# A change to a kernel

A Trainium2 kernel in Tile. Each change is traced through the code before it is run; then its result is given, and at the end why.

## The inputs

From the reference program:

~~~python
D_MODEL = 1024
BATCH = 1
SEQ = 256
DEPTH = 2
BLOCK = 128
EPS = 1e-6
NEG = -1e30
MLA_HEADS = 8
MLA_Q_RANK = 256
MLA_KV_RANK = 128
MLA_NOPE = 64
MLA_ROPE = 32
MLA_V = 64
MLA_WIDTH = MLA_HEADS * MLA_V
ROPE_THETA = 10000.0
SWA_HEADS = 8
SWA_KV_HEADS = 2
SWA_GROUP = SWA_HEADS // SWA_KV_HEADS
SWA_HEAD_DIM = 64
SWA_WINDOW = 128
SWA_WIDTH = SWA_HEADS * SWA_HEAD_DIM
SWA_KV_WIDTH = SWA_KV_HEADS * SWA_HEAD_DIM
DIFF_HEADS = 4
DIFF_HEAD_DIM = 64
DIFF_WIDTH = DIFF_HEADS * 2 * DIFF_HEAD_DIM
REL_BUCKETS = 32
REL_MAX_DIST = 128
REL_HEADS = SWA_HEADS + DIFF_HEADS
N_BRANCH = 3
IN_SPLITS = (MLA_Q_RANK, MLA_KV_RANK, MLA_ROPE, MLA_WIDTH,
             SWA_WIDTH, SWA_KV_WIDTH, SWA_KV_WIDTH, SWA_WIDTH,
             DIFF_WIDTH, DIFF_WIDTH, DIFF_WIDTH, DIFF_WIDTH,
             N_BRANCH * D_MODEL)
IN_COLS = sum(IN_SPLITS)
N_EVEN = (DEPTH + 1) // 2
N_ODD = DEPTH // 2
LRU_WIDTH = D_MODEL // 2
LRU_BLOCKS = 8
LRU_BLOCK = LRU_WIDTH // LRU_BLOCKS
TOP_K = 2
def setup_inputs(seed=0):
    out = dict(first_inputs(seed))
    for name, value in second_inputs(seed + 1).items():
        if name != "x":
            out[name + "_2"] = value
    return out
def setup_inputs(seed=0):
    import zlib
    import numpy as np
    out = dict(_drawn_inputs(seed))
    spreads = {}
    factors = {'g_q': 4.65,
     'sink': 8.0,
     'norm_mix_2': 2.936,
     'norm_ffn_2': 2.77,
     'norm_final_2': 8.11,
     'ev_ga_b_2': 8.0,
     'ev_gx_b_2': 8.0,
     'ev_f_b_2': 15.131,
     'od_gate_b_2': 5.156,
     'od_head_norm_2': 4.667}
    for name, (base, spread) in spreads.items():
        noise = np.random.default_rng([zlib.crc32(name.encode()), seed]).standard_normal(out[name].shape)
        drawn = base * np.exp(spread * noise) if base else spread * noise
        out[name] = __import__('jax').numpy.asarray(drawn.astype(out[name].dtype))
    for name, factor in factors.items():
        out[name] = (out[name] * factor).astype(out[name].dtype)
    return out
~~~

## The kernel

This version passes the check below. Parts that the changes do not touch are left out, as marked.

~~~python
import math
from contextlib import ExitStack
import concourse.bass as bass
import concourse.tile as tile
from concourse import mybir
F32 = mybir.dt.float32
F32R = mybir.dt.float32r
U32 = mybir.dt.uint32
I32 = mybir.dt.int32
AF = mybir.ActivationFunctionType
OP = mybir.AluOpType
AX = mybir.AxisListType
PSUM = bass.MemoryType.PSUM
DRAM = bass.MemoryType.DRAM
EPS = 1e-6
NEG = -1e30
D = 1024
T = 2
# ... lines 19 to 23 left out
def _span(a, b):
    return list(range(a, b))
# ... lines 26 to 32 left out
def _ukv_cols(part):
    c = []
    for h in range(8):
        c += _span(h * 128 + part * 64, h * 128 + part * 64 + 64)
    return c
def layouts():
    L = {}
    def wide(key, idx, rows, c0, c1, n=512):
        return [((key, i), idx, rows, _span(c0 + i * n, min(c0 + i * n + n, c1)))
                for i in range(-(-(c1 - c0) // n))]
    def cut(key, idx, rows, cols, n):
        return [((key, i), idx, rows, cols[i * n:i * n + n]) for i in range(len(cols) // n)]
# ... lines 45 to 52 stand in the diff
        + cut((l, "qb"), (l,), R, _swa_q_cols(), 128)
        + cut((l, "kb"), (l,), R, _span(1440, 1568), 128)
        + cut((l, "vb"), (l,), R, _span(1568, 1696), 128)
        + wide((l, "zb"), (l,), R, 1696, 2208)
        + cut((l, "qc"), (l,), R, _span(2208, 2720), 128)
        + cut((l, "kc"), (l,), R, _span(2720, 3232), 128)
        + wide((l, "vc"), (l,), R, 3232, 3744)
        + wide((l, "zc"), (l,), R, 3744, 4256)
        + wide((l, "g"), (l,), R, 4256, 7328)))
    L["w_uq"] = two(lambda l: wide((l, "uq"), (l,), _span(0, 256), 0, 768, 384))
# ... lines 63 to 65 left out
        L[w] = two(lambda l: wide((l, "wo", b), (l,), _span(0, 512), 0, 1024))
# ... lines 67 to 89 left out
        at = 0
# ... lines 91 to 101 left out
CST = [("ident", 128), ("upper", 128), ("ones", 128), ("lower_s", 128), ("upper_s", 128),
       ("zeros", 128), ("causal", 128), ("iota", 128), ("chunk", 128), ("cos", 128), ("sin", 128), ("rev8", 16)]
def table(fields):
    at, out = 0, {}
# ... lines 106 to 136 left out
    cst = np.concatenate([c[n].astype(f) for n, _ in CST], 1)
# ... lines 138 to 143 left out
    hot = np.zeros((32, 512), f)
    hot[bucket, np.arange(511)] = 1
    far = np.zeros((12, 512), f)
# ... lines 147 to 202 left out
OFF = offsets()
# ... lines 204 to 206 left out
class Gen:
    def __init__(self, tc, A, ctx):
        self.tc, self.nc, self.A, self.ctx = tc, tc.nc, A, ctx
        nc = self.nc
        self.cp = ctx.enter_context(tc.tile_pool(name="keep", bufs=1))
        self.pp = ctx.enter_context(tc.tile_pool(name="ps", bufs=2, space=PSUM))
        cp = self.cp
        self.x = [cp.tile([128, D], F32, name="x%d" % t) for t in range(T)]
        self.cst = cp.tile([128, table(CST)[1]], F32, name="cst")
        self.cols = cp.tile([128, table(COLS)[1]], F32, name="cols")
# ... lines 217 to 228 stand in the diff
        self.xp = ctx.enter_context(tc.tile_pool(name="fm", bufs=1))
        self.sp = ctx.enter_context(tc.tile_pool(name="small", bufs=2))
# ... lines 231 to 236 stand in the diff
    def col(self, n, i=0, w=1):
        a = BF_COLS[n][0] + i
        return self.cols[:, a:a + w]
# ... lines 240 to 250 stand in the diff
        return self.pp.tile([128, 512], F32, name="sb", tag="sb", bufs=2)
    def mb(self):
        return self.pp.tile([128, 512], F32, name="mb", tag="mb", bufs=2)
    def fetch(self, src, n):
        i = self.fetched % sum(r[2] for r in self.rings)
        self.fetched += 1
        for pool, name, bufs in self.rings:
            if i < bufs:
                break
            i -= bufs
        r = pool.tile([128, self.unit], F32, name=name, tag=name, bufs=bufs)
        self.nc.sync.dma_start(r[:, :n], src)
        return r
    def split(self, raw, n):
        nc = self.nc
        h = self.wp.tile([128, self.unit], F32R, name="wh", tag="wh", bufs=self.nparts)
        lo = self.wp.tile([128, self.unit], F32R, name="wl", tag="wl", bufs=self.nparts)
# ... lines 268 to 270 left out
    def flat(self, w, at, per, n):
        a = self.A[w]
        return bass.AP(tensor=a.tensor, offset=a.offset + at, ap=[[per, 128], [1, n]])
    def part(self, w, key, k0, kk):
        at, nk, n = OFF[w, key]
        h, lo = self.split(self.fetch(self.flat(w, at + k0 * n, nk * n, kk * n), kk * n), kk * n)
# ... lines 277 to 280 left out
        mm(ps, ah, bh, start=start, stop=False)
        mm(ps, ah, bl, start=False, stop=False)
        mm(ps, al, bh, start=False, stop=stop)
    def ts(self, w, key, fm, ks=None, outs=None, first=True, last=True, t_outer=False):
        at, nk, n = OFF[w, key]
# ... lines 286 to 305 left out
    def ws(self, w, key, out, xh, xl, nk=8, cols=None, part=None):
        h, lo = part or self.part(w, key, 0, nk)
# ... lines 308 to 320 left out
    def rstd(self, sp, ss, scale, eps):
        v = sp.tile([128, ss.shape[1]], F32, name="var")
        self.nc.vector.tensor_scalar(v, ss, scale, eps, op0=OP.mult, op1=OP.add)
        return self.power(sp, v, [128, ss.shape[1]])
    def to_fm(self, src, nb, dh, dl, scale=None, b0=0):
        nc = self.nc
        for b in range(0, nb, 4):
            m = min(4, nb - b)
            ps = self.mb().rearrange("p (b c) -> p b c", c=128)
            for i in range(m):
                nc.tensor.transpose(ps[:, i, :], src[:, (b + i) * 128:(b + i + 1) * 128], self.ident)
            h, lo = dh[:, b0 + b:b0 + b + m, :], dl[:, b0 + b:b0 + b + m, :]
            if scale is None:
                nc.scalar.activation(h, ps[:, :m, :], AF.Copy)
                nc.vector.tensor_sub(lo, ps[:, :m, :], h.bitcast(F32))
            else:
                for i, j, s in scale(b, m):
                    nc.scalar.activation(h[:, i:j, :], ps[:, i:j, :], AF.Copy, scale=s)
                    nc.vector.scalar_tensor_tensor(lo[:, i:j, :], ps[:, i:j, :], s,
                                                   h[:, i:j, :].bitcast(F32),
                                                   op0=OP.mult, op1=OP.subtract)
    def new_fm(self):
# ... lines 343 to 370 stand in the diff
        self.ca = cp.tile([128, 8], F32, name="ca")
        c = self.col("c", 0, 8)
# ... lines 373 to 389 stand in the diff
        nc.scalar.dma_start(
            bass.AP(tensor=d.tensor, offset=d.offset,
                    ap=[[128 * (SKEW + 1), 12], [SKEW + 1, 128], [1, 512]]),
            tb[:, None, :].to_broadcast([12, 128, 512]))
    def bias(self, pool, h, t):
        b = pool.tile([128, 2, 256], F32, name="bias", bufs=3)
        d = self.skew
        self.nc.sync.dma_start(b, bass.AP(
# ... lines 398 to 432 stand in the diff
        nc.scalar.activation(s, ps, AF.Tanh, scale=0.5)
        nc.vector.scalar_tensor_tensor(s, s, 1.0, ps, op0=OP.add, op1=OP.mult)
        return s
    def exp_rows(self, p, src, nm, sums):
        for i in range(len(sums)):
            self.nc.scalar.activation(p[:, i, :], src[:, i, :], AF.Exp, bias=nm[:, i:i + 1],
                                      accum_out=sums[i])
    def p_fm(self, p, nh, nk=2):
        nc = self.nc
        ps = self.mb()[:, :nh * nk * 128].rearrange("p (h k q) -> p h k q", k=nk, q=128)
# ... lines 443 to 461 left out
    def mla_in(self, l):
        nc, ap = self.nc, self.ap
# ... lines 464 to 470 stand in the diff
            tok = slice(t * 128, t * 128 + 128)
            ss = self.sp.tile([128, 2], F32, name="ss")
            j = self.sp.tile([128, 512], F32, name="junk", bufs=1)
            nc.scalar.activation(j[:, :256], ps[:, :256], AF.Square, accum_out=ss[:, 0:1])
            nc.scalar.activation(j[:, 256:384], ps[:, 256:384], AF.Square, accum_out=ss[:, 1:2])
            v = self.sp.tile([128, 2], F32, name="var")
            nc.vector.tensor_scalar(v[:, 0:1], ss[:, 0:1], 1.0 / 256, EPS, op0=OP.mult, op1=OP.add)
            nc.vector.tensor_scalar(v[:, 1:2], ss[:, 1:2], 1.0 / 128, EPS, op0=OP.mult, op1=OP.add)
# ... lines 479 to 483 left out
            pt = self.mb().rearrange("p (b c) -> p b c", c=128)
# ... lines 485 to 495 left out
    def rope(self, dst, src, t, scaled, n):
        nc, ap = self.nc, self.ap
        ca, sa = self.c("cos"), self.c("sin")
# ... lines 499 to 501 left out
        def tab(x, i, j):
# ... lines 503 to 507 left out
    def mla_up(self, l):
        nc, mp, ap = self.nc, self.mp, self.ap
# ... lines 510 to 521 left out
        for t in range(T):
            qt = mp.tile([128, 8, 128], F32, name="qT", bufs=2)
            for g in range(2):
                pt = self.mb().rearrange("p (b c) -> p b c", c=128)
# ... lines 526 to 531 left out
        for b in range(2):
            ps = self.mm().rearrange("p (b c) -> p b c", c=256)
            for i in range(2):
                c = (2 * b + i) * 128
                self.ws(None, None, ps[:, i, :], kh, kl, 1, slice(c, c + 128), part)
            kt = self.kT[b].rearrange("p (b two) c -> p b two c", two=2)
            nc.scalar.activation(kt[0:64, :, 0, :], ps[0:64], AF.Copy)
# ... lines 539 to 543 left out
        for t in range(T):
            v = mp.tile([128, 512], F32, name="v", bufs=3)
# ... lines 546 to 553 stand in the diff
        oh, ol = self.branch_out()
        for t in range(T):
            sums = mp.tile([128, 8], F32, name="sums")
            op = self.mb()
            for hp in range(4):
                sp = self.sb().rearrange("p (i k) -> p i k", k=256)
                for i in range(2):
                    h = 2 * hp + i
                    nc.tensor.matmul(sp[:, i, :], self.qT[t][:96, h, :],
# ... lines 563 to 569 stand in the diff
                    h = 2 * hp + i
                    for k in range(2):
# ... lines 572 to 575 left out
            s = slice(t * 128, t * 128 + 128)
            self.to_fm(ob, 4, oh[:, :, s], ol[:, :, s])
        return oh, ol
    def silz(self, l, which):
        return [self.silu2(ps) for ps in self.ts("w_in", ((l, which), 0), self.fmx)]
    def heads_fm(self, w, key, nb, name, scale, bufs):
        out = self.mp.tile([128, nb, 256], F32, name=name, bufs=bufs)
        for b in range(0, nb, 2):
            m = min(2, nb - b)
            ps = self.mm().rearrange("p (b c) -> p b c", c=256)
            for i in range(m):
                self.ws(w, (key, b + i), ps[:, i, :], self.xh, self.xl)
            self.nc.scalar.activation(out[:, b:b + m, :], ps[:, :m, :], AF.Copy, scale=scale)
        return out
# ... lines 590 to 596 stand in the diff
            v = mp.tile([128, 512], F32, name="v", bufs=3)
            nc.scalar.activation(v[:, :128], outs[t], AF.Copy)
            self.v.append(v)
    def add_max(self, dst, ps, bias, first, m):
        self.nc.vector.tensor_tensor_reduce(dst, ps, bias, 1.0, first, OP.add, OP.max, m)
    def swa(self, l, sil):
        nc, mp = self.nc, self.mp
        sink = self.br("sink%d" % l)
        oh, ol = self.branch_out()
        for t in range(T):
# ... lines 607 to 609 left out
            op = self.mb()
            for j in range(2):
                for g in range(2):
# ... lines 613 to 619 stand in the diff
                                         self.qT[gs, 2 * j + i, t * 128:t * 128 + 128],
                                         self.kT[gs, 0, :], start=True, stop=True)
# ... lines 622 to 640 left out
            s = slice(t * 128, t * 128 + 128)
            self.to_fm(ob, 4, oh[:, :, s], ol[:, :, s])
        return oh, ol
# ... lines 644 to 650 stand in the diff
            v = mp.tile([128, 512], F32, name="v", bufs=3)
            nc.scalar.activation(v, outs[t], AF.Copy)
            self.v.append(v)
    def diff(self, l, sil):
        nc, mp = self.nc, self.mp
# ... lines 656 to 668 left out
        oh, ol = self.branch_out()
        for t in range(T):
            sums = mp.tile([128, 2, 4], F32, name="sumd")
            op = self.mb()
            for j in range(2):
                bias = self.bias(self.bp, 8 + 2 * j, t)
                ps, pc = [], []
                for c in range(2):
                    sp = self.sb().rearrange("p (i k) -> p i k", k=256)
                    cs = slice(c * 64, c * 64 + 64)
                    for i in range(2):
                        nc.tensor.matmul(sp[:, i, :], self.qT[cs, 2 * j + i, t * 128:t * 128 + 128],
# ... lines 681 to 687 stand in the diff
                    n = mp.tile([128, 2], F32, name="nm2", bufs=4)
                    nc.vector.tensor_scalar(n, m, -1.0, None, op0=OP.mult)
                    self.exp_rows(p, p, n, [sums[:, c, 2 * j + i:2 * j + i + 1] for i in range(2)])
                    pc.append(p)
                s0, s1 = (sums[:, c, 2 * j:2 * j + 2] for c in range(2))
                cf = mp.tile([128, 2], F32, name="cf")
                nc.vector.reciprocal(cf, s1)
# ... lines 695 to 705 left out
            ss = mp.tile([128, 4], F32, name="dss")
            for h in range(4):
                jt = self.sp.tile([128, 512], F32, name="junk", bufs=1)
                nc.scalar.activation(jt[:, :128], op[:, h * 128:h * 128 + 128], AF.Square,
                                     accum_out=ss[:, h:h + 1])
# ... lines 711 to 724 left out
        nc, fp = self.nc, self.fp
# ... lines 726 to 731 left out
    def join(self, l, b, o, gt):
        nc, fp = self.nc, self.fp
        oh, ol = o
        def fm(k, t):
            s = slice(t * 128, t * 128 + 128)
            return oh[:, k, s], ol[:, k, s]
        if b == 0:
            self.y = [fp.tile([128, D], F32, name="y", bufs=2) for _ in range(T)]
        for n in range(2):
            s = slice(n * 512, n * 512 + 512)
            outs = self.ts(("w_o_mla", "w_o_swa", "w_o_diff")[b], ((l, "wo", b), n), fm)
            for t in range(T):
                if b == 0:
# ... lines 745 to 779 stand in the diff
            en = ctx.enter_context
            dp = en(tc.tile_pool(name="dram", bufs=1, space=DRAM))
            self.np_ = en(tc.tile_pool(name="mod", bufs=1))
# ... lines 783 to 798 stand in the diff
                with tc.tile_pool(name="bias%d" % l, bufs=2) as self.bp:
                    self.swa_in(l)
                    gt = self.gates(l, 0)
# ... lines 802 to 819 stand in the diff
        nc = self.nc
        z, q, s = (pool.tile([128, w], F32, name=name + i) for i in "zqs")
        nc.vector.tensor_scalar(z, e, 2.0, None, op0=OP.add)
# ... lines 823 to 825 left out
        nc.vector.tensor_scalar(s, q, 2.0 / 17, 2.0 / 15, op0=OP.mult, op1=OP.add)
        for n in (13, 11, 9, 7, 5, 3, 1):
            nc.vector.tensor_mul(s, s, q)
            nc.vector.tensor_scalar(s, s, 2.0 / n, None, op0=OP.add)
# ... lines 830 to 846 left out
    def even(self):
        tc, nc, A = self.tc, self.nc, self.A
        with ExitStack() as ctx:
            en = ctx.enter_context
            self.mp = mp = en(tc.tile_pool(name="eat", bufs=2))
# ... lines 852 to 854 left out
            for n in ("ev_ga_w_2", "ev_gx_w_2"):
                w = fp.tile([128, 4, 128], F32, name=n)
                nc.gpsimd.memset(w, 0.0)
                for p in range(2):
                    nc.scalar.dma_start(w[p * 64:p * 64 + 64, :, p * 64:p * 64 + 64], bass.AP(
                        tensor=A[n].tensor, offset=A[n].offset + p * 4096,
                        ap=[[64, 64], [8192, 4], [1, 64]]))
                bd.append(w)
# ... lines 863 to 866 left out
            ls = self.soft_minus(fp, self.col("lam", 0, 4), 4, "sl")
# ... lines 868 to 874 stand in the diff
                ps = self.mm().rearrange("p (b c) -> p b c", c=256)
                for i in range(2):
                    self.ws("ev_w_in_2", ("xr", b + i), ps[:, i, :], self.xh, self.xl)
                nc.scalar.activation(xr[:, b:b + 2, 3:259], ps, AF.Copy)
            xc = fp.tile([128, 4, 256], F32, name="xc")
            for b in range(4):
                nc.vector.tensor_scalar(xc[:, b, :], xr[:, b, 0:256], self.col("conv_w", b),
                                        self.col("conv_b", b), op0=OP.mult, op1=OP.add)
# ... lines 883 to 893 left out
            th = []
# ... lines 895 to 953 left out
    def fox(self, lf, mh, ml):
        nc, mp = self.nc, self.mp
        a = BF_CST["ones"][0]
        ones_lower = self.cst[:, a:a + 256]
        a = BF_CST["zeros"][0]
        mask = self.cst[:, a:a + 256]
        for t in range(T):
            nk = t + 1
            w = nk * 128
            tok = slice(t * 128, t * 128 + 128)
            sums = mp.tile([128, 8], F32, name="sums")
            op = self.mb()
# ... lines 966 to 972 stand in the diff
                    hs = [2 * (b + i) + par for i in range(2)]
                    for i, h in enumerate(hs):
# ... lines 975 to 977 left out
                        nc.tensor.matmul(sp[:, i, :w], self.qT[ds, b + i, tok],
                                         self.kT[ds, b + i, :w], start=True, stop=False)
# ... lines 980 to 991 left out
                    for i, h in enumerate(hs):
                        for k in range(nk):
                            nc.tensor.matmul(op[:, h * 64:h * 64 + 64], pT[:, i, k, :],
                                             self.v[k][:, h * 64:h * 64 + 64],
                                             start=k == 0, stop=k == nk - 1)
            ob = self.finish(op, sums, None, 8)
            self.to_fm(ob, 4, mh[:, :, tok], ml[:, :, tok], b0=4)
    def ffn(self):
        tc, nc = self.tc, self.nc
        with ExitStack() as ctx:
            en = ctx.enter_context
            fp = en(tc.tile_pool(name="fmx", bufs=2))
# ... lines 1004 to 1010 stand in the diff
            for b in range(nb):
                ps = self.mm().rearrange("p (b c) -> p b c", c=256)
                self.ws("ev_ffn_w1_2", ("f1", b), ps[:, 0, :], self.xh, self.xl)
                self.ws("ev_ffn_w3_2", ("f3", b), ps[:, 1, :], self.xh, self.xl)
                u = fp.tile([128, 256], F32, name="fu")
                nc.scalar.activation(u, ps[:, 0, :], AF.Tanh, scale=0.5)
                nc.vector.scalar_tensor_tensor(u, u, 1.0, ps[:, 0, :], op0=OP.add, op1=OP.mult)
                nc.vector.tensor_mul(u, u, ps[:, 1, :])
                nc.scalar.activation(ah[:, b, :], u, AF.Copy, scale=0.5)
# ... lines 1020 to 1034 left out
    def odd(self):
        tc, nc, A = self.tc, self.nc, self.A
        with ExitStack() as ctx:
            en = ctx.enter_context
            self.mp = mp = en(tc.tile_pool(name="oat", bufs=2))
            fp = en(tc.tile_pool(name="omx", bufs=1))
            g = self.gain("norm_mix1")
            gw = fp.tile([16, 512], F32, name="gw")
            nc.scalar.dma_start(gw, A["od_gate_w2_2"])
# ... lines 1044 to 1047 left out
            nc.vector.tensor_copy(chunk, self.c("chunk"))
            hn = fp.tile([128, 8], F32, name="hn")
# ... lines 1050 to 1056 stand in the diff
                l = fp.tile([128, 16], F32, name="l", bufs=2)
                nc.vector.tensor_copy(l, ol[t])
                pt = self.mb()
                nc.tensor.transpose(pt[:16, :128], l, self.ident)
                nc.scalar.activation(lt[:, t * 128:t * 128 + 128], pt[:16, :128], AF.Copy)
# ... lines 1062 to 1076 left out
            def flat(x):
                return x.rearrange("p a b -> p (a b)")
# ... lines 1079 to 1154 left out
            for t in range(T):
                tok = slice(t * 128, t * 128 + 128)
                for b in range(0, 4, 2):
# ... lines 1158 to 1168 left out
                    ss = mp.tile([128, 2], F32, name="gss")
                    for i in range(2):
                        j = self.sp.tile([128, 512], F32, name="junk", bufs=1)
                        nc.scalar.activation(j[:, :256], ps[:, i, :], AF.Square,
                                             accum_out=ss[:, i:i + 1])
# ... lines 1174 to 1183 left out
            def fm(k, t):
                s = slice(t * 128, t * 128 + 128)
                return mh[:, k, s], ml[:, k, s]
            self.residual("od_w_out_2", "odo", fm)
    def route(self, fp):
        tc, nc, A = self.tc, self.nc, self.A
        g = self.gain("norm_ffn1")
        rt = fp.tile([128, 8, 8], F32, name="rt")
        nc.scalar.dma_start(rt, A["od_router_2"])
        h2, l2 = (x.rearrange("p (t a) b -> p t (a b)", t=2) for x in self.new_fm())
# ... lines 1194 to 1210 stand in the diff
            nc.vector.tensor_copy(lg[:, t, :], ps[:, :8])
        rev = self.c("rev8").rearrange("p (t e) -> p t e", e=8)
        B = [128, 2, 8]
        def tiny(n, w=8):
            return fp.tile([128, 2, w], F32, name=n)
        def top(l, n):
            m, eq, j, oh = tiny(n + "m", 1), tiny(n + "q"), tiny(n + "j", 1), tiny(n + "o")
            nc.vector.tensor_reduce(m, l, axis=AX.X, op=OP.max)
            nc.vector.tensor_tensor(eq, l, m.to_broadcast(B), op=OP.is_equal)
# ... lines 1220 to 1233 left out
        G, M, tmp = tiny("rG"), tiny("rM"), tiny("rT")
# ... lines 1235 to 1239 left out
        ps = self.mb()
        nc.tensor.matmul(ps[:, 0:8], self.c("upper_s"), M[:, 0, :], start=True, stop=True)
        nc.vector.tensor_copy(pos[:, 0, :], ps[:, 0:8])
        ps = self.mb()
        nc.tensor.matmul(ps[:, 0:8], self.c("ones"), M[:, 0, :], start=True, stop=False)
        nc.tensor.matmul(ps[:, 0:8], self.c("upper_s"), M[:, 1, :], start=False, stop=True)
        nc.vector.tensor_copy(pos[:, 1, :], ps[:, 0:8])
        ps = self.mb()
        nc.tensor.matmul(ps[:, 0:8], self.c("ones"), M[:, 0, :], start=True, stop=False)
        nc.tensor.matmul(ps[:, 0:8], self.c("ones"), M[:, 1, :], start=False, stop=True)
# ... lines 1250 to 1253 left out
        half = tiny("rG5")
        nc.vector.tensor_scalar(half, G, 0.5, None, op0=OP.mult)
# ... lines 1256 to 1263 left out
        pt = self.mb()
# ... lines 1265 to 1270 left out
        for src, dst in ((self.th, eh), (self.tl, el)):
# ... lines 1272 to 1311 left out
        src = self.ev[w][e, c, :, k * 512:k * 512 + m]
        r = self.fetch(src if len(src.shape) == 2 else src.rearrange("e p m -> (e p) m"), m)
        h, lo = self.split(r, m)
# ... lines 1315 to 1318 left out
        yh = pool.tile([128, D], F32R, name="yh", bufs=1)
        yl = pool.tile([128, D], F32R, name="yl", bufs=1)
# ... lines 1321 to 1332 left out
    def crowded(self, fp, dp, G, M, pos):
# ... lines 1334 to 1336 left out
        with tc.If(most > 128):
# ... lines 1338 to 1344 left out
            with tc.For_i(0, NE, 1) as i:
# ... lines 1346 to 1348 left out
                two = [[c[:, 2 * j + t:2 * j + t + 1] for t in range(T)] for j in range(3)]
# ... lines 1350 to 1354 left out
    def moe(self, out, final=True):
        tc, nc = self.tc, self.nc
        with ExitStack() as ctx:
            en = ctx.enter_context
            dp = en(tc.tile_pool(name="dram2", bufs=1, space=DRAM))
# ... lines 1360 to 1364 left out
            G, M, pos = self.route(fp)
# ... lines 1366 to 1370 left out
            for i, (e, c) in enumerate(steps):
# ... lines 1372 to 1381 left out
                if c == 6:
                    self.spread(yo, ga[e][2], cols(G, e), fp)
            self.crowded(fp, dp, G, M, pos)
# ... lines 1385 to 1392 stand in the diff
def program(tc, A, out, ctx, parts=("L0", "L1", "even", "ffn", "odd", "moe", "final")):
    g = Gen(tc, A, ctx)
# ... lines 1395 to 1400 stand in the diff
    if "ffn" in parts:
# ... lines 1402 to 1408 left out
def kernel(**inputs):
# ... lines 1410 to 1414 left out
    for n, a in pack(inputs, np).items():
        arrays["in_%s_dram" % n] = a
        args[n] = nc.dram_tensor("in_%s_dram" % n, a.shape, mybir.dt.from_np(a.dtype),
                                 kind="ExternalInput").ap()
# ... lines 1419 to 1423 left out
~~~

## The check

Each version is built for the chip and then run in the instruction-level simulator with its race detector on. The run must end, and the outputs must be finite and agree with the reference within bounds. A version can fail by a data race, a semaphore race, a deadlock, NaN or inf, wrong values, a read of memory that it has not written, or a refusal by the build. The simulator fills memory that was never written with NaN and refuses most reads of bytes that still belong to an earlier tile. Tile gives a tile its slot at its first write; tiles of one tag take their slots in the order in which the code first writes them, while other ready work may be reordered; a deadlock over slots is found when the kernel is built.

## Change 1, to the kernel above

~~~diff
--- before.py
+++ after.py
@@ -45,8 +45,10 @@
     def two(f):
         return [g for l in range(2) for g in f(l)]
     R = _span(0, 1024)
-    L["w_ada"] = two(lambda l: [((l, "ada", i), (l,), R, _span(i * 1024, i * 1024 + 1024))
-                                for i in range(3)])
+    L["w_ada"] = two(lambda l: (
+        [((l, "in", i), (l,), R, _span(1024 + i * 256, 1280 + i * 256) + _span(i * 256, i * 256 + 256))
+         for i in range(4)]
+        + [((l, "gate", i), (l,), R, _span(2048 + i * 512, 2560 + i * 512)) for i in range(2)]))
     L["w_in"] = two(lambda l: (
         [(((l, "A"), 0), (l,), R, _span(0, 416))]
         + wide((l, "za"), (l,), R, 416, 928)
@@ -217,12 +219,6 @@
         self.bro = cp.tile([128, table(BRO)[1]], F32, name="bro")
         self.mhalf = cp.tile([128, 8], F32, name="mhalf")
         nc.sync.dma_start(self.cols, A["cols"])
-        for t in range(T):
-            nc.sync.dma_start(self.x[t], A["x"][t * 128:t * 128 + 128, :])
-        nc.scalar.dma_start(self.cst, A["cst"])
-        m = A["bro"].shape[1]
-        nc.scalar.dma_start(self.bro, bass.AP(tensor=A["bro"].tensor, offset=A["bro"].offset,
-                                              ap=[[0, 128], [1, m]]))
         nc.gpsimd.memset(self.mhalf, -0.5)
         self.ident = self.c("ident")
         self.wp = ctx.enter_context(tc.tile_pool(name="w", bufs=4))
@@ -231,6 +227,16 @@
         self.unit, self.nparts = 1024, 5
         self.rings = [(self.wp, "raw", 4)]
         self.fetched = 0
+    def begin(self):
+        nc, A = self.nc, self.A
+        nc.sync.dma_start(self.cst, A["cst"])
+        for t in range(T):
+            nc.sync.dma_start(self.x[t], A["x"][t * 128:t * 128 + 128, :])
+    def begin_rest(self):
+        m = self.A["bro"].shape[1]
+        a = self.A["bro"]
+        self.nc.sync.dma_start(self.bro, bass.AP(tensor=a.tensor, offset=a.offset,
+                                                 ap=[[0, 128], [1, m]]))
     def c(self, n):
         a, w = BF_CST[n]
         return self.cst[:, a:a + w]
@@ -240,11 +246,11 @@
     def br(self, n):
         a, w = BF_BRO[n]
         return self.bro[:, a:a + w]
-    def row(self, dst, n):
+    def row(self, dst, n, c=0):
         i = ROWS.index(n)
         a = self.A["rows"]
-        self.nc.sync.dma_start(dst, bass.AP(tensor=a.tensor, offset=a.offset + i * D,
-                                            ap=[[0, 128], [1, D]]))
+        self.nc.sync.dma_start(dst, bass.AP(tensor=a.tensor, offset=a.offset + i * D + c,
+                                            ap=[[0, 128], [1, dst.shape[1]]]))
     def mm(self):
         return self.pp.tile([128, 512], F32, name="mm", tag="mm", bufs=4)
     def sb(self):
@@ -343,28 +349,34 @@
         self.xh = self.xp.tile([128, 8, 256], F32R, name="xh")
         self.xl = self.xp.tile([128, 8, 256], F32R, name="xl")
         return self.xh, self.xl
-    def sumsq(self, sp, src, n=1):
-        w = src.shape[1] // 2
-        ss = sp.tile([128, 2], F32, name="ss")
-        for i in range(2):
+    def squares(self, srcs):
+        nc, sp = self.nc, self.sp
+        ss = sp.tile([128, 2], F32, name="xss", bufs=4)
+        for i, src in enumerate(srcs):
             j = sp.tile([128, 512], F32, name="junk", bufs=1)
-            self.nc.scalar.activation(j[:, :w], src[:, i * w:i * w + w], AF.Square,
-                                      accum_out=ss[:, i:i + 1])
-        s = sp.tile([128, 1], F32, name="ss1")
-        self.nc.vector.tensor_add(s, ss[:, 0:1], ss[:, 1:2])
+            nc.scalar.activation(j, src, AF.Square, accum_out=ss[:, i:i + 1])
+        s = sp.tile([128, 1], F32, name="xss1", bufs=4)
+        nc.vector.tensor_add(s, ss[:, 0:1], ss[:, 1:2])
         return s
-    def norm(self, sp, t, g, b=None):
+    def halves(self, x):
+        return [x[:, 0:512], x[:, 512:1024]]
+    def x_rstd(self, t):
+        return self.rstd(self.sp, self.squares(self.halves(self.x[t])), 1.0 / D, EPS)
+    def scaled(self, t, r, s, g, b=None):
         nc = self.nc
-        r = self.rstd(sp, self.sumsq(sp, self.x[t]), 1.0 / D, EPS)
-        xn = self.xp.tile([128, D], F32, name="xn")
-        nc.vector.scalar_tensor_tensor(xn, self.x[t], r, g, op0=OP.mult, op1=OP.mult)
+        n = s.stop - s.start
+        xn = self.xp.tile([128, 512], F32, name="xn", bufs=2)[:, :n]
+        nc.vector.scalar_tensor_tensor(xn, self.x[t][:, s], r, g, op0=OP.mult, op1=OP.mult)
         if b is not None:
             nc.vector.tensor_add(xn, xn, b)
-        s = slice(t * 128, t * 128 + 128)
-        return xn, s
-    def norm_fm(self, sp, t, g, b=None):
-        xn, s = self.norm(sp, t, g, b)
-        self.to_fm(xn, 8, self.xh[:, :, s], self.xl[:, :, s])
+        return xn
+    def norm_fm(self, t, g, b=None):
+        r = self.x_rstd(t)
+        tok = slice(t * 128, t * 128 + 128)
+        w = D // len(g)
+        for i in range(len(g)):
+            xn = self.scaled(t, r, slice(i * w, i * w + w), g[i], b and b[i])
+            self.to_fm(xn, w // 128, self.xh[:, :, tok], self.xl[:, :, tok], b0=i * w // 128)
     def prepare(self):
         nc, cp, A = self.nc, self.cp, self.A
         th = cp.tile([128, 8], F32, name="cth")
@@ -373,17 +385,17 @@
         nc.scalar.activation(th, c, AF.Tanh, scale=0.5)
         nc.vector.scalar_tensor_tensor(th, th, 1.0, c, op0=OP.add, op1=OP.mult)
         nc.vector.tensor_scalar(self.ca, th, 0.5, None, op0=OP.mult)
-    def bias_table(self, pool, dp):
+    def bias_table(self, dp):
         nc, A = self.nc, self.A
-        hot = pool.tile([32, 512], F32, name="hot")
-        far = pool.tile([12, 512], F32, name="far")
-        rb = pool.tile([32, 12], F32, name="rb")
+        hot = self.mp.tile([32, 512], F32, name="hot", tag="p", bufs=4)
+        far = self.mp.tile([12, 512], F32, name="far", tag="p", bufs=4)
+        rb = self.sp.tile([32, 12], F32, name="rb", bufs=1)
         nc.scalar.dma_start(hot, A["hot"])
         nc.scalar.dma_start(far, A["far"])
         nc.scalar.dma_start(rb, A["rel_bias"])
         ps = self.mb()
         nc.tensor.matmul(ps[:12, :], rb, hot, start=True, stop=True)
-        tb = pool.tile([12, 512], F32, name="tb")
+        tb = far
         nc.vector.tensor_add(tb, ps[:12, :], far)
         self.skew = dp.tile([12, 128 * (SKEW + 1)], F32, name="skew")
         d = self.skew
@@ -398,35 +410,48 @@
             tensor=d.tensor, offset=d.offset + h * 128 * (SKEW + 1) + 127 + 128 * (1 - t),
             ap=[[SKEW, 128], [128 * (SKEW + 1), 2], [1, 256]]))
         return b
-    def ada(self, l, i, consume):
+    def ada(self, l, kind, i, b0):
         nc, A = self.nc, self.A
-        acc = self.np_.tile([128, D], F32, name="acc", bufs=1)
+        acc = self.np_.tile([128, 512], F32, name="acc", bufs=2)
         nc.gpsimd.memset(acc, 0.0)
         b = A["b_ada"]
-        nc.sync.dma_start(acc[0:1, :], b[l:l + 1, i * D:i * D + D])
-        at, nk, n = OFF["w_ada", (l, "ada", i)]
-        for k in range(nk):
-            raw = self.fetch(self.flat("w_ada", at + k * n, nk * n, n), n)
-            nc.vector.scalar_tensor_tensor(acc, raw[:, :n], self.ca[:, k:k + 1], acc,
-                                           op0=OP.mult, op1=OP.add)
-        for half in range(2):
-            ps = self.mb()
-            s = slice(half * 512, half * 512 + 512)
-            nc.tensor.matmul(ps, self.c("ones"), acc[:, s], start=True, stop=True)
-            consume(s, ps)
-    def ada_in(self, l):
+        w = 512 // len(b0)
+        for j, c in enumerate(b0):
+            nc.sync.dma_start(acc[0:1, j * w:j * w + w], b[l:l + 1, c:c + w])
+        at, nk, n = OFF["w_ada", (l, kind, i)]
+        for k in range(0, nk, 2):
+            raw = self.fetch(self.flat("w_ada", at + k * n, nk * n, 2 * n), 2 * n)
+            for j in range(2):
+                nc.vector.scalar_tensor_tensor(acc, raw[:, j * n:j * n + n],
+                                               self.ca[:, k + j:k + j + 1], acc,
+                                               op0=OP.mult, op1=OP.add)
+        h = self.np_.tile([128, 512], F32R, name="acch")
+        lo = self.np_.tile([128, 512], F32R, name="accl")
+        nc.scalar.activation(h, acc, AF.Copy)
+        nc.vector.tensor_sub(lo, acc, h.bitcast(F32))
+        ps = self.mb()
+        nc.tensor.matmul(ps, self.ones, h, start=True, stop=False)
+        nc.tensor.matmul(ps, self.ones, lo, start=False, stop=True)
+        return ps
+    def ada_in(self, l, q):
         nc = self.nc
-        self.gA = self.xp.tile([128, D], F32, name="gA")
-        self.gB = self.np_.tile([128, D], F32, name="gB")
-        self.row(self.gA, "g_pre%d" % l)
-        A, B = self.gA, self.gB
-        self.ada(l, 1, lambda s, ps: nc.vector.scalar_tensor_tensor(
-            A[:, s], ps, 1.0, A[:, s], op0=OP.add, op1=OP.mult))
-        self.ada(l, 0, lambda s, ps: nc.scalar.activation(B[:, s], ps, AF.Copy))
+        if q == 0:
+            self.ab = []
+        g = self.np_.tile([128, 256], F32, name="gpre", bufs=2)
+        self.row(g, "g_pre%d" % l, q * 256)
+        ps = self.ada(l, "in", q, (1024 + q * 256, q * 256))
+        ab = self.np_.tile([128, 512], F32, name="AB", bufs=4)
+        nc.vector.scalar_tensor_tensor(ab[:, 0:256], ps[:, 0:256], 1.0,
+                                       g, op0=OP.add, op1=OP.mult)
+        nc.scalar.activation(ab[:, 256:512], ps[:, 256:512], AF.Copy)
+        self.ab.append(ab)
     def ada_gate(self, l):
         self.gG = G = self.np_.tile([128, D], F32, name="gG")
         self.row(G, "g_post%d" % l)
-        self.ada(l, 2, lambda s, ps: self.nc.vector.tensor_mul(G[:, s], ps, G[:, s]))
+        for i in range(2):
+            s = slice(i * 512, i * 512 + 512)
+            ps = self.ada(l, "gate", i, (2048 + i * 512,))
+            self.nc.vector.tensor_mul(G[:, s], ps, G[:, s])
     def silu2(self, ps):
         nc, mp = self.nc, self.mp
         s = mp.tile([128, 512], F32, name="sil", bufs=3)
@@ -464,7 +489,7 @@
         outs = self.ts("w_in", ((l, "A"), 0), self.fmx, t_outer=True)
         self.cqh = ap.tile([128, 3, 256], F32R, name="cqh")
         self.cql = ap.tile([128, 3, 256], F32R, name="cql")
-        self.kT = [self.mp.tile([128, 4, 256], F32, name="kT", bufs=3) for _ in range(2)]
+        self.kT = [self.mp.tile([128, 4, 256], F32, name="kT", bufs=2) for _ in range(2)]
         sc = [self.col("g_q%d" % l, 0), self.col("g_q%d" % l, 1), self.col("g_kv%d" % l)]
         for t in range(T):
             ps = outs[t]
@@ -546,8 +571,8 @@
             nc.scalar.activation(v, outs[t], AF.Copy)
             self.v.append(v)
     def branch_out(self):
-        oh = self.fp.tile([128, 4, 256], F32R, name="oh", tag="fm4", bufs=4)
-        ol = self.fp.tile([128, 4, 256], F32R, name="ol", tag="fm4", bufs=4)
+        oh = self.fp.tile([128, 4, 256], F32R, name="oh", tag="fm4", bufs=2)
+        ol = self.fp.tile([128, 4, 256], F32R, name="ol", tag="fm4", bufs=2)
         return oh, ol
     def mla(self, l, sil):
         nc, mp = self.nc, self.mp
@@ -563,7 +588,7 @@
                                      self.kT[h // 4][:96, h % 4, :], start=True, stop=True)
                 nm = mp.tile([128, 2], F32, name="nm", bufs=4)
                 nc.vector.tensor_reduce(nm, sp, axis=AX.X, op=OP.max, negate=True)
-                p = mp.tile([128, 2, 256], F32, name="p", bufs=4)
+                p = mp.tile([128, 2, 256], F32, name="p", tag="p", bufs=4)
                 self.exp_rows(p, sp, nm, [sums[:, 2 * hp + i:2 * hp + i + 1] for i in range(2)])
                 pT = self.p_fm(p, 2)
                 for i in range(2):
@@ -590,7 +615,7 @@
     def swa_in(self, l):
         nc, mp = self.nc, self.mp
         self.qT = self.heads_fm("w_in", (l, "qb"), 4, "qT", 0.125, 2)
-        self.kT = self.heads_fm("w_in", (l, "kb"), 1, "kT", 1.0, 3)
+        self.kT = self.heads_fm("w_in", (l, "kb"), 1, "kS", 1.0, 1)
         outs = self.ts("w_in", ((l, "vb"), 0), self.fmx)
         self.v = []
         for t in range(T):
@@ -613,7 +638,7 @@
                     h0 = g * 4 + 2 * j
                     bias = self.bias(self.bp, h0, t)
                     sp = self.sb().rearrange("p (i k) -> p i k", k=256)
-                    p = mp.tile([128, 2, 256], F32, name="p", bufs=4)
+                    p = mp.tile([128, 2, 256], F32, name="p", tag="p", bufs=4)
                     gs = slice(g * 64, g * 64 + 64)
                     for i in range(2):
                         nc.tensor.matmul(sp[:, i, :],
@@ -644,7 +669,7 @@
     def diff_in(self, l):
         nc, mp = self.nc, self.mp
         self.qT = self.heads_fm("w_in", (l, "qc"), 4, "qT", 0.125, 2)
-        self.kT = self.heads_fm("w_in", (l, "kc"), 4, "kT", 1.0, 3)
+        self.kT = self.heads_fm("w_in", (l, "kc"), 4, "kT", 1.0, 2)
         outs = self.ts("w_in", ((l, "vc"), 0), self.fmx)
         self.v = []
         for t in range(T):
@@ -681,7 +706,7 @@
                                          self.kT[cs, 2 * j + i, :], start=True, stop=True)
                     ps.append(sp)
                 for c in range(2):
-                    p = mp.tile([128, 2, 256], F32, name="p", bufs=4)
+                    p = mp.tile([128, 2, 256], F32, name="p", tag="p", bufs=4)
                     m = mp.tile([128, 2], F32, name="nm", bufs=4)
                     for i in range(2):
                         self.add_max(p[:, i, :], ps[c][:, i, :], bias[:, i, :], -3e38, m[:, i:i + 1])
@@ -745,35 +770,31 @@
                     nc.vector.scalar_tensor_tensor(self.y[t][:, s], gt[t][:, s], 1.0, outs[t],
                                                    op0=OP.add, op1=OP.mult)
                 else:
-                    tmp = fp.tile([128, 512], F32, name="tmp", bufs=1)
+                    tmp = fp.tile([128, 512], F32, name="tmp", bufs=2)
                     nc.vector.scalar_tensor_tensor(tmp, gt[t][:, s], 1.0, outs[t],
                                                    op0=OP.add, op1=OP.mult)
                     nc.vector.tensor_add(self.y[t][:, s], self.y[t][:, s], tmp)
     def merge(self, l):
         nc, fp = self.nc, self.fp
-        yf = []
-        for t in range(T):
-            h = fp.tile([128, 8, 128], F32R, name="yh", tag="fm4", bufs=4)
-            lo = fp.tile([128, 8, 128], F32R, name="yl", tag="fm4", bufs=4)
-            self.to_fm(self.y[t], 8, h, lo)
-            yf.append((h, lo))
+        yh, yl = self.new_fm()
+        for t in range(T):
+            s = slice(t * 128, t * 128 + 128)
+            self.to_fm(self.y[t], 8, yh[:, :, s], yl[:, :, s])
         def fm(k, t):
-            return yf[t][0][:, k, :], yf[t][1][:, k, :]
+            s = slice(t * 128, t * 128 + 128)
+            return yh[:, k, s], yl[:, k, s]
         o = [self.ts("w_out", ((l, "out"), n), fm, t_outer=n == 1) for n in range(2)]
         for t in range(T):
-            ss = self.sp.tile([128, 2], F32, name="ss")
+            ss = self.squares([o[n][t] for n in range(2)])
+            tmp = []
             for n in range(2):
-                j = self.sp.tile([128, 512], F32, name="junk", bufs=1)
-                nc.scalar.activation(j, o[n][t], AF.Square, accum_out=ss[:, n:n + 1])
-            s1 = self.sp.tile([128, 1], F32, name="ss1")
-            nc.vector.tensor_add(s1, ss[:, 0:1], ss[:, 1:2])
-            r = self.rstd(self.sp, s1, 1.0 / D, 16 * EPS)
+                z = fp.tile([128, 512], F32, name="tmp", bufs=2)
+                nc.vector.tensor_mul(z, o[n][t], self.gG[:, n * 512:n * 512 + 512])
+                tmp.append(z)
+            r = self.rstd(self.sp, ss, 1.0 / D, 16 * EPS)
             for n in range(2):
-                s = slice(n * 512, n * 512 + 512)
-                tmp = fp.tile([128, 512], F32, name="tmp", bufs=1)
-                nc.vector.scalar_tensor_tensor(tmp, o[n][t], r, self.gG[:, s],
-                                               op0=OP.mult, op1=OP.mult)
-                nc.vector.tensor_add(self.x[t][:, s], self.x[t][:, s], tmp)
+                x = self.x[t][:, n * 512:n * 512 + 512]
+                nc.vector.scalar_tensor_tensor(x, tmp[n], r, x, op0=OP.mult, op1=OP.add)
     def first(self, layers=(0, 1)):
         tc = self.tc
         with ExitStack() as ctx:
@@ -783,16 +804,26 @@
             self.mp = en(tc.tile_pool(name="att", bufs=2))
             self.fp = en(tc.tile_pool(name="mix", bufs=2))
             self.prepare()
-            self.ada_in(layers[0])
-            with tc.tile_pool(name="tab", bufs=1) as tp:
-                self.bias_table(tp, dp)
+            l0 = layers[0]
+            self.ones = self.np_.tile([128, 128], F32R, name="ones")
+            for q in range(4):
+                self.ada_in(l0, q)
+                if q == 0:
+                    self.begin()
+                    self.tc.nc.scalar.activation(self.ones, self.c("ones"), AF.Copy)
             for l in layers:
                 self.new_fm()
-                for t in range(T):
-                    self.norm_fm(self.sp, t, self.gA, self.gB)
+                A, B = ([ab[:, i:i + 256] for ab in self.ab] for i in (0, 256))
+                if l == l0:
+                    self.norm_first(A, B)
+                else:
+                    for t in range(T):
+                        self.norm_fm(t, A, B)
                 with tc.tile_pool(name="mla%d" % l, bufs=1) as self.ap:
                     self.mla_in(l)
-                    self.ada_gate(l)
+                    if l == l0:
+                        self.begin_rest()
+                        self.bias_table(dp)
                     self.mla_up(l)
                     sil = self.silz(l, "za")
                     o_a = self.mla(l, sil)
@@ -802,18 +833,33 @@
                     sil = self.silz(l, "zb")
                     self.join(l, 0, o_a, gt)
                     o_b = self.swa(l, sil)
+                    self.ada_gate(l)
                     self.diff_in(l)
                     gt = self.gates(l, 1)
                     sil = self.silz(l, "zc")
                     self.join(l, 1, o_b, gt)
                     if l + 1 in layers:
-                        self.ada_in(l + 1)
+                        for q in range(4):
+                            self.ada_in(l + 1, q)
                     o_c = self.diff(l, sil)
                 gt = self.gates(l, 2)
                 self.join(l, 2, o_c, gt)
                 self.merge(l)
+    def norm_first(self, A, B):
+        nc = self.nc
+        r = [self.x_rstd(t) for t in range(T)]
+        for q in range(4):
+            ps = self.mb().rearrange("p (b c) -> p b c", c=256)
+            for t in range(T):
+                xn = self.scaled(t, r[t], slice(q * 256, q * 256 + 256), A[q], B[q])
+                for i in range(2):
+                    nc.tensor.transpose(ps[:, i, t * 128:t * 128 + 128], xn[:, i * 128:i * 128 + 128],
+                                        self.ident)
+            h, lo = self.xh[:, 2 * q:2 * q + 2, :], self.xl[:, 2 * q:2 * q + 2, :]
+            nc.scalar.activation(h, ps, AF.Copy)
+            nc.vector.tensor_sub(lo, ps, h.bitcast(F32))
     def gain(self, n):
-        g = self.xp.tile([128, D], F32, name="gA")
+        g = self.gp.tile([128, D], F32, name="gA")
         self.row(g, n)
         return g
     def log1p(self, pool, e, w, name):
@@ -868,7 +914,7 @@
             nc.vector.tensor_scalar(sp2, ls, -2.0, None, op0=OP.mult)
             self.new_fm()
             for t in range(T):
-                self.norm_fm(self.sp, t, g)
+                self.norm_fm(t, self.halves(g))
             xr = fp.tile([128, 4, 259], F32, name="xr")
             nc.gpsimd.memset(xr[:, :, 0:3], 0.0)
             for b in range(0, 4, 2):
@@ -966,7 +1012,7 @@
             for b in range(0, 4, 2):
                 for par in range(2):
                     sp = self.sb().rearrange("p (i k) -> p i k", k=256)
-                    p = mp.tile([128, 2, 256], F32, name="p", bufs=4)
+                    p = mp.tile([128, 2, 256], F32, name="p", tag="p", bufs=4)
                     m = mp.tile([128, 2], F32, name="nm", bufs=4)
                     n = mp.tile([128, 2], F32, name="nm2", bufs=4)
                     ds = slice(par * 64, par * 64 + 64)
@@ -1004,7 +1050,7 @@
             g = self.gain("norm_ffn0")
             self.new_fm()
             for t in range(T):
-                self.norm_fm(self.sp, t, g)
+                self.norm_fm(t, self.halves(g))
             nb = FF // 128
             ah = fp.tile([128, nb, 256], F32R, name="ah", bufs=1)
             al = fp.tile([128, nb, 256], F32R, name="al", bufs=1)
@@ -1050,7 +1096,7 @@
             nc.vector.tensor_scalar(hn, self.col("head_norm", 0, 8), 0.5, None, op0=OP.mult)
             self.new_fm()
             for t in range(T):
-                self.norm_fm(self.sp, t, g)
+                self.norm_fm(t, self.halves(g))
             ol = self.ts("od_w_in_2", ("lr", 0), self.fmx)
             lt = fp.tile([16, 256], F32, name="lt")
             for t in range(T):
@@ -1194,17 +1240,17 @@
         self.th, self.tl = [h2[:, t, :] for t in range(T)], [l2[:, t, :] for t in range(T)]
         lg = fp.tile([128, 2, 8], F32, name="lg")
         for t in range(T):
-            xn, _ = self.norm(self.sp, t, g)
-            h, lo = self.th[t], self.tl[t]
-            nc.scalar.activation(h, xn, AF.Copy)
-            nc.vector.tensor_sub(lo, xn, h.bitcast(F32))
-            f = fp.tile([128, 8, 128], F32, name="tf")
-            for b in range(0, 8, 4):
+            r = self.x_rstd(t)
+            f = fp.tile([128, 8, 128], F32, name="tf", bufs=2)
+            for i in range(2):
+                s = slice(i * 512, i * 512 + 512)
+                xn = self.scaled(t, r, s, g[:, s])
+                nc.scalar.activation(self.th[t][:, s], xn, AF.Copy)
+                nc.vector.tensor_sub(self.tl[t][:, s], xn, self.th[t][:, s].bitcast(F32))
                 pt = self.mb().rearrange("p (b c) -> p b c", c=128)
-                for i in range(4):
-                    nc.tensor.transpose(pt[:, i, :], xn[:, (b + i) * 128:(b + i) * 128 + 128],
-                                        self.ident)
-                nc.scalar.activation(f[:, b:b + 4, :], pt, AF.Copy)
+                for j in range(4):
+                    nc.tensor.transpose(pt[:, j, :], xn[:, j * 128:j * 128 + 128], self.ident)
+                nc.scalar.activation(f[:, 4 * i:4 * i + 4, :], pt, AF.Copy)
             ps = self.mb()
             for k in range(8):
                 nc.tensor.matmul(ps[:, :8], f[:, k, :], rt[:, k, :], start=k == 0, stop=k == 7)
@@ -1385,8 +1431,9 @@
             if final:
                 gf = self.gain("norm_final")
                 for t in range(T):
-                    r = self.rstd(self.sp, self.sumsq(self.sp, self.x[t]), 1.0 / D, EPS)
-                    nc.vector.scalar_tensor_tensor(self.x[t], self.x[t], r, gf, op0=OP.mult, op1=OP.mult)
+                    r = self.x_rstd(t)
+                    for x, g in zip(self.halves(self.x[t]), self.halves(gf)):
+                        nc.vector.scalar_tensor_tensor(x, x, r, g, op0=OP.mult, op1=OP.mult)
     def store(self, out):
         for t in range(T):
             self.nc.sync.dma_start(out[t * 128:t * 128 + 128, :], self.x[t])
@@ -1395,6 +1442,10 @@
     ls = [l for l in range(2) if "L%d" % l in parts]
     if ls:
         g.first(ls)
+    else:
+        g.begin()
+        g.begin_rest()
+    g.gp = ctx.enter_context(tc.tile_pool(name="gain", bufs=1))
     if "even" in parts:
         g.even()
     ring = ctx.enter_context(tc.tile_pool(name="ring", bufs=1, side="right"))
~~~

### Trace

1. Hunks in order.
   - `layouts`: `w_ada` becomes four "in" groups (256 scale + 256 shift columns) and two "gate" groups of 512, per layer.
   - `__init__`: the loads of `x`, `cst` and `bro` leave. `begin` loads `cst` and `x`; `begin_rest` loads `bro`.
   - `row` takes a column offset and the destination's width.
   - `sumsq`/`norm` become `squares`, `x_rstd`, `scaled` and a list-based `norm_fm`. Tags: `xss`, `xss1` (4), `xn` (2 x 512).
   - `bias_table`: `hot` and `far` use tag "p" of `mp`; `tb = far`.
   - `ada`: 512 wide, two k per fetch, `acc` split into `acch`/`accl`, two matmuls with `self.ones`.
   - `ada_in` is per quarter into `AB` (4); `ada_gate` is two halves.
   - `kT` goes 3 to 2; swa gets `kS` (1); `fm4` goes 4 to 2; `tmp` 1 to 2.
   - `merge` uses `new_fm` and an in-place update of `x`.
   - `first` is reordered: `self.ones` is made there, and `norm_first` is new.
   - `gain` moves to pool `gp`; `route` and the final norm work in halves; `program` calls `begin` when no layer runs.

2. Weight layout. Group q lists columns 1024+256q.. and then 256q.., so n = 512. With `R` of 1024 rows and k-tiles of 128, nk = 8. The fetch covers 2n = 1024 floats, equal to `self.unit = 1024`. Trips are k = 0, 2, 4, 6, with columns `ca[:, k + j]` reaching 7 at the end. The bias goes to `acc[0:1, 0:256]` from 1024+256q and to `acc[0:1, 256:512]` from 256q, the same order as the columns. For a gate, w = 512 and c = 2048 or 2560. The indices agree.

3. Moved loads: who writes `cols` before `prepare`? `nc.sync.dma_start(self.cols, A["cols"])` stays in `__init__`, and `prepare` reads only `self.col("c", 0, 8)` in its printed lines. That read has its writer.

4. Who writes `self.ones` before `ada` reads it? `first` runs `self.ones = self.np_.tile([128, 128], F32R, name="ones")`, which writes nothing. The loop then starts:
   - q = 0: `self.ada_in(l0, q)` is called first.
   - Inside it, `ps = self.ada(l, "in", q, (1024 + q * 256, q * 256))`.
   - `ada` ends in `nc.tensor.matmul(ps, self.ones, h, start=True, stop=False)` and a second matmul with `lo`. Both read all 128x128 of `self.ones`.
   - Only after `ada_in` returns does `if q == 0:` run `self.begin()` and `self.tc.nc.scalar.activation(self.ones, self.c("ones"), AF.Copy)`.

5. Could an earlier write exist? The tile is new, made two lines above the loop. Between its creation and the first matmul stand only the `ada_in(l0, 0)` lines: the row load into `g`, the memset and bias DMA of `acc`, fetches, multiply-adds, and the writes of `h` and `lo`. None names `self.ones`. `prepare` ran before the tile existed. Its source `self.cst` is unwritten then too, because its DMA now sits in `begin`.

6. Could the scheduler put the activation ahead of the matmul? Dependencies are recorded from the order in which the code issues accesses. The matmul's read precedes the activation's write, so the recorded relation is write-after-read: the activation must follow the matmul. Semaphores generated from that relation keep the wrong order. Moreover a tile takes its slot at its first write, so this read comes before the tile owns bytes at all. At q = 1, 2 and 3 the matmul follows the activation and is sound; only quarter 0 is affected.

7. Consequence if the read were let through: `ab[:, 0:256]` and `ab[:, 256:512]` of quarter 0 derive from `ps`. They scale and shift columns 0..255 of normalized `x` in `norm_first`, so never-written bytes would reach every later value. The unwritten read itself is met before that.

8. Remaining places. `norm_first`: each quarter fills a [128, 2, 256] PSUM tile, 2 KiB, one bank, by four 128x128 transposes with i, t in 0..1. Every column is written before `activation(h, ps, ...)`. `self.ident` is a view of `cst`, loaded in `begin` before this use.

9. `fm4` with 2 slots: `mla` takes both. `self.join(l, 0, o_a, gt)` is issued before `o_b = self.swa(l, sil)`, and `self.join(l, 1, o_b, gt)` before `o_c = self.diff(l, sil)`. `merge` no longer uses the tag. Each pair's readers are issued before the next pair's writers, so no cycle arises.

10. `kT` with 2 slots: `mla_in` takes two, last read in `mla`. `diff_in` takes one afterwards, and the next layer's pair follows `diff`. swa's single `kS` is read in `swa` and renewed one layer later. This closes.

11. `merge`: `new_fm` rebinds `xh`/`xl` after `gates(l, 2)`, the last reader of the normalized input. `fm` reads the local `yh`/`yl`. In `merge` each token tile holds two `tmp` tiles until its update, and t = 1 waits on t = 0's finished readers. For `AB`, layer 1's four tiles are first written in `diff`'s neighbourhood, long after `norm_first` read layer 0's four.

12. `bias_table`: `hot` and `far` take two of four "p" slots before `mla` writes any `p`. `tb = far` adds elementwise onto itself at equal addresses, then is sent by DMA. `begin_rest` is issued before `swa` reads `self.br("sink%d" % l)`. The in-place final norm uses the same elements for input and output. Operands of the new matmuls are both F32R; they lie in SBUF with output in PSUM, and that placement is what the Trainium skill's SBUF and PSUM pages require of TensorE.

13. Weighing. The one fault found is the read of `self.ones` in `ada_in(l0, 0)` before any write. It is certain on every schedule, and it is the earliest matmul of the program. NaN downstream would be its consequence, and a builder complaint about a tile with no writer would be the same fault seen earlier. The forecast is a failure by a read of memory never written.

Verdict before the run: it reads memory that it has not written, or goes out of bounds (chance of passing: 4 in 100).

### Result

The version read memory that it had not written, or went out of bounds.

~~~text
RuntimeError: Attempt to read data for sbuf tensor ones_94 (id: 14) accessed memory that's uninitialized
~~~

## Trying a fix

Steps 4 to 6 found this fault. `ones_94` in the message is the `self.ones` tile, read by quarter 0's matmul before any write. A repair must fill it before `ada_in(l0, 0)`; a memset needs no `cst`, so `begin` may stay after quarter 0.

~~~diff
--- before.py
+++ after.py
@@ -807,9 +807,11 @@
             l0 = layers[0]
             self.ones = self.np_.tile([128, 128], F32R, name="ones")
+            j = self.sp.tile([128, 512], F32, name="junk", bufs=1)
+            tc.nc.gpsimd.memset(j[:, :128], 1.0)
+            tc.nc.scalar.activation(self.ones, j[:, :128], AF.Copy)
             for q in range(4):
                 self.ada_in(l0, q)
                 if q == 0:
                     self.begin()
-                    self.tc.nc.scalar.activation(self.ones, self.c("ones"), AF.Copy)
             for l in layers:
                 self.new_fm()
~~~

The memset and the copy are issued before the first `ada`, so every matmul on `self.ones` depends on a write. The `junk` tag of `sp` already exists with this shape and one buffer, so no space is added, and its slot is free again after the copy. The value 1.0 is exact in F32R. The remaining risk is a second fault, in values or in a later read, that the early stop hid; the printed code shows none. Chance of passing: 86 in 100.

The patched version passed the check.

The run confirms that `self.ones` now has a writer before its first reader, and that no second fault was hidden behind the stop; the patched version was not run on a chip. The patch cures the fault. `begin` stays after quarter 0, so no part of the change is given up; the only added tie is one early use of the `junk` slot. The printed code shows no other place to mend.

## Why change 1 failed

The rule that decides the case is that a tile's reader needs a writer issued before it in the code. A read issued before the only write is recorded as write-after-read, so scheduling preserves the wrong order. This comes from the code's order and from the program-order dependency tracking that Tile records. Before the change, `ada` used `self.c("ones")` and `cst` was loaded in `__init__`; that protected it. By the code's own order a chip would multiply quarter 0 by whatever SBUF held (not run).

The trace in hindsight. The forecast was right and reached the cause. Step 4 decided it by setting the call of `ada_in` against the later activation, and step 6 closed the escape through reordering.

Step 5 is false in "made two lines above the loop": in the failing version the `self.ones` line stands directly above `for q in range(4):`.

Step 6's remark that the read "comes before the tile owns bytes at all" is not settled by the result: the simulator refused the read for being uninitialized. The finding does not depend on it.

The result settles step 13's open alternative, "a builder complaint about a tile with no writer": the simulator raised the error. A deadlock over slots is found at the build, and the failing version got past its build into the simulator, so the slot counts of steps 9 and 10 made no such deadlock.

To carry over. When a change moves a tile's first writer later, or gives a reader a new tile, check that no reader, the first trip of a loop included, comes before that writer in the code's order.
